# A change to a kernel

A Trainium2 kernel in Tile. Each change is traced through the code before it is run; then its result is given, and at the end why.

## The inputs

From the reference program:

~~~python
D_MODEL = 1024
BATCH = 1
SEQ = 256
DEPTH = 2
HEAD_DIM = 64
ATTN_BLOCK = 128
DIL_PATTERNS = ((128, 1), (512, 4), (2048, 16))
N_DIL = 3
DIL_HEADS = 6
CONV_WIDTH = 384
CONV_K = 3
NSA_Q_HEADS = 6
NSA_KV_HEADS = 2
NSA_GROUP = NSA_Q_HEADS // NSA_KV_HEADS
CMP_BLOCK = 32
CMP_STRIDE = 16
CMP_HIDDEN = 128
SEL_BLOCK = 64
N_SEL = 16
NSA_WINDOW = 512
N_NSA_BRANCH = 3
SWA_Q_HEADS = 6
SWA_KV_HEADS = 2
SWA_GROUP = SWA_Q_HEADS // SWA_KV_HEADS
SWA_WINDOW = 128
BRANCH_WIDTH = 384
N_BRANCH = 4
D_FF = 2816
N_EXPERTS = 8
TOP_K = 2
D_FF_EXPERT = 3584
PLE_DIM = 256
LN_EPS = 1e-5
ALPHA = (2 * DEPTH) ** 0.25
BETA = (8 * DEPTH) ** -0.25
NEG_INF = -1e30
DIL_WIDTH = N_DIL * DIL_HEADS * HEAD_DIM
NSA_KV_WIDTH = NSA_KV_HEADS * HEAD_DIM
SWA_KV_WIDTH = SWA_KV_HEADS * HEAD_DIM
N_IN = sum(COLUMN_SIZES)
kernel_name = 'hybrid_dilated_conv_nsa_swa_moe_deepnorm'
~~~

The reference program's inputs, by name, type and shape:

~~~text
x: float32 [1, 256, 1024]
p: float32 [2, 1, 256, 256]
w_in: float32 [2, 1024, 6418]
conv_w: float32 [2, 3, 384]
cmp_pos: float32 [2, 2, 32, 64]
cmp_w1: float32 [2, 2, 2048, 128]
cmp_b1: float32 [2, 2, 128]
cmp_w2: float32 [2, 2, 128, 64]
cmp_b2: float32 [2, 2, 64]
sinks: float32 [2, 6]
w_branch: float32 [2, 4, 384, 1024]
w_merge_gate: float32 [2, 4, 1024, 1024]
b_merge_gate: float32 [2, 4, 1024]
w_out: float32 [2, 1024, 1024]
ln_mix_g: float32 [2, 1024]
ln_mix_b: float32 [2, 1024]
ffn_w_gate: float32 [1, 1024, 2816]
ffn_w_up: float32 [1, 1024, 2816]
ffn_w_down: float32 [1, 2816, 1024]
w_router: float32 [1, 1024, 8]
b_router: float32 [1, 8]
moe_w_gate: float32 [1, 8, 1024, 3584]
moe_w_up: float32 [1, 8, 1024, 3584]
moe_w_down: float32 [1, 8, 3584, 1024]
ple_w: float32 [2, 256, 1024]
ple_gate_w: float32 [2, 1024, 1024]
ple_gate_b: float32 [2, 1024]
ln_ffn_g: float32 [2, 1024]
ln_ffn_b: float32 [2, 1024]
~~~

## The kernel

This version passes the check below. Parts that the changes do not touch are left out, as marked.

~~~python
from contextlib import ExitStack
import concourse.bass as bass
import concourse.tile as tile
from concourse import mybir
from concourse.masks import make_identity
F32 = mybir.dt.float32
F32R = mybir.dt.float32r
BF16 = mybir.dt.bfloat16
I32 = mybir.dt.int32
AF = mybir.ActivationFunctionType
ALU = mybir.AluOpType
AX = mybir.AxisListType
PSUM = bass.MemoryType.PSUM
P = 128
S = 256
NT = S // P
D = 1024
KD = D // P
DEPTH = 2
NF = 2816 // P
NE = 8
FE = 3584
NFB = FE // 512
NVC = 260
NV = 6 * NVC
WCOL = 4 * NVC
ALPHA = (2 * DEPTH) ** 0.25
EPS = 1e-5
BIG = 1e30
GELU_C = 0.7978845608028654
PP_CONV, PP_POS, PP_B1, PP_B2K, PP_BM, PP_N = 0, 9, 41, 43, 44, 76
RW_GM, RW_BM, RW_GF, RW_BF, RW_PB, RW_V2, RW_SK, RW_N = 0, 1024, 2048, 3072, 4096, 5120, 5184, 5190
def build(ctx, tc, d):
    nc = tc.nc
    v, sc, te, gp = nc.vector, nc.scalar, nc.tensor, nc.gpsimd
    sb = ctx.enter_context(tc.tile_pool(name="sb", bufs=1))
    NRAW, NWS = 7, 3
    def stile(shape, dt, tag, bufs=1, pool=sb):
        return pool.tile(shape, dt, tag=tag, name=tag, bufs=bufs)
    ident = stile([P, P], F32, "ident")
    make_identity(nc, ident)
    ones_bf = stile([P, P], BF16, "ones_bf")
    v.memset(ones_bf, 1.0)
    mhalf = stile([P, 2], F32, "mhalf")
    v.memset(mhalf, -0.5)
    def load(src, cols):
        raw = stile([P, WCOL], F32, "raw", NRAW)
        nc.sync.dma_start(raw[:, :cols], src)
        return raw
    def split_into(hi, lo, src):
        sc.copy(hi, src)
        v.tensor_tensor(lo, src, hi.bitcast(F32), ALU.subtract)
    def wsplit(src, cols):
        raw = load(src, cols)
        hi = stile([P, WCOL], F32R, "wh", NWS)
        lo = stile([P, WCOL], F32R, "wl", NWS)
        split_into(hi[:, :cols], lo[:, :cols], raw[:, :cols])
        return hi, lo
    def mm3(ps, a, b, asl, bsl, first, last):
        (ah, al), (bh, bl) = a, b
        te.matmul(ps, ah[asl], bh[bsl], start=first, stop=False)
        te.matmul(ps, ah[asl], bl[bsl], start=False, stop=False)
        te.matmul(ps, al[asl], bh[bsl], start=False, stop=last)
    def cs(c0, n):
        return (slice(None), slice(c0, c0 + n))
    def rows_tile(i, off, n, tag="row", bufs=2):
        t = stile([P, n], F32, tag, bufs)
        nc.sync.dma_start(t, d["rows"][i:i + 1, off:off + n].broadcast_to([P, n]))
        return t
    xt_h = stile([P, KD, S], F32R, "xth")
    xt_l = stile([P, KD, S], F32R, "xtl")
    x_tok = []
    def layer_norm(y, g, b, out):
        st = stile([P, 2, 6], F32, "lnst", 2)
        for c in range(2):
            v.bn_stats(st[:, c, :], y[:, c * 512:(c + 1) * 512])
        mv = stile([P, 2], F32, "lnmv", 2)
        v.bn_aggr(mv, st)
        r = stile([P, 2], F32, "lnr", 2)
        v.tensor_scalar(r[:, 0:1], mv[:, 1:2], EPS, None, ALU.add)
        gp.tensor_tensor(r[:, 1:2], r[:, 0:1], mhalf[:, 0:1], ALU.pow)
        v.tensor_scalar(out, y, mv[:, 0:1], r[:, 1:2], ALU.subtract, ALU.mult)
        v.tensor_tensor(out, out, g, ALU.mult)
        v.tensor_tensor(out, out, b, ALU.add)
    def to_xt(ps_pool, x, t, h, l):
        for q in range(2):
            ps = ps_pool.tile([P, 512], F32, tag="mm", name="mm", bufs=3)
            for c in range(4):
                k = 4 * q + c
                te.transpose(ps[:, c * P:(c + 1) * P], x[:, k * P:(k + 1) * P], ident)
            psv = ps.rearrange("p (c n) -> p c n", c=4)
            split_into(h[:, 4 * q:4 * q + 4, t * P:(t + 1) * P],
                       l[:, 4 * q:4 * q + 4, t * P:(t + 1) * P], psv)
    with tc.tile_pool(name="mixc", bufs=1) as cp, \
         tc.tile_pool(name="psa", bufs=1, space=PSUM) as pa:
        def mm_ps():
            return pa.tile([P, 512], F32, tag="mm", name="mm", bufs=3)
        def po_ps():
            return pa.tile([P, 512], F32, tag="po", name="po", bufs=1)
        def sc_ps():
            return pa.tile([P, 1024], F32, tag="sc", name="sc", bufs=2)
        for q in range(2):
            xr = stile([P, 4, S], F32, "x", 4)
            nc.sync.dma_start(xr, d["xt"][:, 4 * q:4 * q + 4, :])
            split_into(xt_h[:, 4 * q:4 * q + 4, :], xt_l[:, 4 * q:4 * q + 4, :], xr)
        for t in range(NT):
            xx = stile([P, D], F32, "x", 4)
            nc.sync.dma_start(xx, d["x"][t])
            x_tok.append(xx)
        ma0 = stile([P, 3, P], F32, "ma0", 1, cp)
        ma1 = stile([P, 3, S], F32, "ma1", 1, cp)
        mc1 = stile([P, S], F32, "mc1", 1, cp)
        md1 = stile([P, S], F32, "md1", 1, cp)
        mcmp = stile([P, 2, 16], F32, "mcmp", 1, cp)
        vis = stile([P, 1], F32, "vis", 1, cp)
        ii = stile([P, S], I32, "ii", 1, cp)
        ff = stile([P, S], F32, "ff", 1, cp)
        def keep(ap, n, base, step, cm, fill=BIG):
            gp.affine_select(ap, ap, pattern=[[step, n]], compare_op=ALU.is_ge, fill=fill, base=base,
                             channel_multiplier=cm)
        for m in (ma0, ma1, mc1, md1, mcmp):
            v.memset(m, 0.0)
        for g, mod in ((1, 4), (2, 16)):
            gp.iota(ii, pattern=[[-1, S]], base=S, channel_multiplier=1)
            v.tensor_scalar(ii, ii, mod - 1, None, ALU.bitwise_and)
            v.tensor_copy(ff, ii)
            v.tensor_scalar(ff, ff, 0.0, BIG, ALU.not_equal, ALU.mult)
            v.tensor_copy(ma0[:, g, :], ff[:, :P])
            v.tensor_copy(ma1[:, g, :], ff)
        for g in range(3):
            keep(ma0[:, g, :], P, 0, -1, 1)
            keep(ma1[:, g, :], S, P, -1, 1)
        keep(ma1[:, 0, :], S, 0, 1, -1)
        keep(mc1, S, P, -1, 1)
        keep(md1, S, P, -1, 1)
        keep(md1, S, -1, 1, -1)
        for t in range(NT):
            keep(mcmp[:, t, :], 16, t * P - 31, -16, 1)
        v.memset(vis, 1.0)
        keep(vis, 1, -31, 0, 1, fill=0.0)
        for i in range(DEPTH):
            with tc.tile_pool(name=f"mix{i}", bufs=1) as mp:
                pp = stile([P, PP_N], F32, "pp", 1, mp)
                nc.sync.dma_start(pp, d["pp"][i])
                bmh = stile([P, 32], F32, "bmh", 1, mp)
                v.tensor_scalar(bmh, pp[:, PP_BM:PP_BM + 32], 0.5, None, ALU.mult)
                small = rows_tile(i, RW_V2, RW_N - RW_V2, "small", 1)
                b2v = small[:, :64]
                nsk = stile([P, 6], F32, "nsk", 1, mp)
# ... lines 150 to 153 left out
                def zmm():
                    f = zidx[0]
                    zidx[0] += 1
                    w = wsplit(d["wz"][i, f], 1024)
                    ps = mm_ps()
                    for k in range(KD):
                        mm3(ps[:, :S], w, (xt_h, xt_l), cs(k * P, P), (slice(None), k), k == 0, k == KD - 1)
                    return ps
                def ztile(scale=None, tag="za", bufs=16, off=0, width=S):
                    ps = zmm()
                    z = stile([P, width], F32, tag, bufs, mp)
                    if scale is None:
                        v.tensor_copy(z[:, off:off + S], ps[:, :S])
                    else:
                        sc.mul(z[:, off:off + S], ps[:, :S], scale)
                    return z
                NSC = -0.125
                za = {}
                def z_a(j):
                    for g in range(3):
                        za["q", g, j] = ztile(NSC)
                        za["k", g, j] = ztile()
                vt = stile([P, NT, NV], F32, "vt", 1, mp)
                def z_v():
                    for c in range(6):
                        pst = [mm_ps() for _ in range(NT)]
                        for half in range(2):
                            w = wsplit(d["wv"][i, 2 * c + half], WCOL)
                            for kk in range(4):
                                k = 4 * half + kk
                                for t in range(NT):
                                    mm3(pst[t][:, :NVC], (xt_h, xt_l), w, (slice(None), k, slice(t * P, t * P + P)),
                                        cs(kk * NVC, NVC), k == 0, k == KD - 1)
                        for t in range(NT):
                            (sc.copy if t else v.tensor_copy)(vt[:, t, c * NVC:(c + 1) * NVC], pst[t][:, :NVC])
                def branch_out(ps, hi, lo, scale):
                    sc.mul(hi, ps, scale)
                    v.scalar_tensor_tensor(lo, ps, scale, hi.bitcast(F32), ALU.mult, ALU.subtract)
                def new_branch():
                    return [(stile([P, S], F32R, "brh", 9, mp), stile([P, S], F32R, "brl", 9, mp)) for _ in range(3)]
                def soft_tile():
                    return stile([P, 3 * S], F32, "ms", 2, mp)
                def pt_tile():
                    return stile([P, 3 * S], F32, "pt", 2, mp)
                def sm(n):
                    return stile([P, n], F32, f"sm{n}", 6, mp)
# ... lines 200 to 267 left out
                        f = stile([P, 2, 272], F32, "pt", 2, mp)
# ... lines 269 to 273 left out
                        g = stile([P, 16, 2, 16], F32, "ms", 2, mp)
# ... lines 275 to 317 left out
                def nsa_gates():
                    w = load(d["wgn"][i], KD * 18)
                    hi = stile([P, WCOL], F32R, "wh", NWS)
                    lo = stile([P, WCOL], F32R, "wl", NWS)
                    split_into(hi[:, :KD * 18], lo[:, :KD * 18], w[:, :KD * 18])
                    ps = mm_ps()
                    for k in range(KD):
                        mm3(ps[:18, :S], (hi, lo), (xt_h, xt_l), cs(k * 18, 18), (slice(None), k), k == 0, k == KD - 1)
                    gz = stile([18, S], F32, "gz", 1, mp)
                    sc.activation(gz, ps[:18, :S], AF.Tanh, scale=0.5)
                    ps = mm_ps()
                    gt = stile([P, NT, 3, 6], F32, "gtok", 1, mp)
                    for t in range(NT):
                        te.transpose(ps[:, t * 18:t * 18 + 18], gz[:, t * P:(t + 1) * P], ident[:18, :18])
                    v.tensor_scalar(gt.rearrange("p t b h -> p (t b h)"), ps[:, :36], 1.0, None, ALU.add)
                    v.tensor_scalar(gt[:, 0, 0, :], gt[:, 0, 0, :], vis, None, ALU.mult)
                    return gt
                def attn_c(br, zq, zs, zw, vc, gt):
                    for j in range(3):
                        for t in range(NT):
# ... lines 338 to 376 left out
                def conv(br):
                    for j in range(3):
                        gb, gc, hb = (ztile() for _ in range(3))
                        u = stile([P, S + 2], F32, "cu", 2, mp)
                        v.memset(u[:, 0:2], 0.0)
                        v.tensor_tensor(u[:, 2:], gc, hb, ALU.mult)
                        y = stile([P, S], F32, "cy", 2, mp)
                        cw = pp[:, PP_CONV + 3 * j:PP_CONV + 3 * j + 3]
                        v.tensor_scalar(y, u[:, 0:S], cw[:, 0:1], None, ALU.mult)
                        v.scalar_tensor_tensor(y, u[:, 1:S + 1], cw[:, 1:2], y, ALU.mult, ALU.add)
                        v.scalar_tensor_tensor(y, u[:, 2:S + 2], cw[:, 2:3], y, ALU.mult, ALU.add)
                        v.tensor_tensor(y, y, gb, ALU.mult)
                        branch_out(y, br[j][0], br[j][1], 0.5)
                merged = stile([P, KD, S], F32, "merged", 1, mp)
                m_split = [None] * KD
                def gates(m):
                    gs = []
                    for j in range(KD):
                        w = wsplit(d["wmg"][i, m, j], 1024)
                        ps = mm_ps()
                        for k in range(KD):
                            mm3(ps[:, :S], w, (xt_h, xt_l), cs(k * P, P), (slice(None), k), k == 0, k == KD - 1)
                        g = stile([P, S], F32, "gt", 10, mp)
                        sc.activation(g, ps[:, :S], AF.Tanh, bias=bmh[:, m * 8 + j:m * 8 + j + 1], scale=0.5)
                        gs.append(g)
                    return gs
                def merge(m, br, gs, first, last):
                    for jp in range(4):
                        w = wsplit(d["wbr"][i, m, jp], 768)
                        for j2 in range(2):
                            j = 2 * jp + j2
                            ps = mm_ps()
                            for k in range(3):
                                mm3(ps[:, :S], w, br[k], cs((j2 * 3 + k) * P, P), cs(0, S), k == 0, k == 2)
                            dst = merged[:, j, :] if first else gs[j]
                            v.scalar_tensor_tensor(dst, gs[j], 1.0, ps[:, :S], ALU.add, ALU.mult)
                            if not first:
                                gp.tensor_tensor(merged[:, j, :], merged[:, j, :], gs[j], ALU.add)
                            if last:
                                hi = stile([P, S], F32R, "za", 16, mp)
                                lo = stile([P, S], F32R, "za", 16, mp)
                                split_into(hi, lo, merged[:, j, :])
                                m_split[j] = (hi, lo)
# ... lines 420 to 429 left out
                sc.activation(zs[:, 0:16], psk[:, 0:16], AF.Identity, bias=pp[:, PP_B2K:PP_B2K + 1], scale=0.5)
                attn_a(2, br_a)
                zw = ztile(None, "zc", 8)
                zqc = [ztile(NSC, "zc", 8) for _ in range(3)]
                gt = nsa_gates()
                zk = ztile(None, "zc", 8)
                zqd = [ztile(NSC, "zc", 8) for _ in range(3)]
                gs = gates(0)
                merge(0, br_a, gs, True, False)
                br_c = new_branch()
                attn_c(br_c, zqc, zs, zw, vc, gt)
                br_d = new_branch()
                attn_d(br_d, zqd, zk)
                br_b = new_branch()
                conv(br_b)
                gs = gates(1)
                merge(1, br_b, gs, False, False)
                gs = gates(2)
                merge(2, br_c, gs, False, False)
                gs = gates(3)
                merge(3, br_d, gs, False, True)
                def tok_proj(pss, n, wsrc, act, tag=None):
                    for k in range(n):
                        w = wsplit(wsrc(k), 1024)
                        for t in range(NT):
                            for c in range(2):
                                a, sl = act(k, t)
                                mm3(pss[t][:, c * 512:(c + 1) * 512], a, w, sl, cs(c * 512, 512), k == 0, k == n - 1)
                pso = [sc_ps() for _ in range(NT)]
                tok_proj(pso, KD, lambda k: d["wo"][i, k], lambda k, t: (m_split[k], cs(t * P, P)))
                praw = stile([P, 2, S], F32, "praw", 1, mp)
                nc.sync.dma_start(praw, d["pt"][i])
                ph = stile([P, 2, S], F32R, "ph", 1, mp)
                pl = stile([P, 2, S], F32R, "pl", 1, mp)
                sc.mul(ph, praw, 0.5)
                v.scalar_tensor_tensor(pl, praw, 0.5, ph.bitcast(F32), ALU.mult, ALU.subtract)
                wp = [wsplit(d["wple"][i, k], 1024) for k in range(2)]
                pw = []
                for t in range(NT):
                    pw.append([])
                    for c in range(2):
                        ps = mm_ps()
                        for k in range(2):
                            mm3(ps, (ph, pl), wp[k], (slice(None), k, slice(t * P, t * P + P)), cs(c * 512, 512),
                                k == 0, k == 1)
                        o = stile([P, 512], F32, "ms" if c else "pt", 2, mp)
                        sc.copy(o, ps)
                        pw[t].append(o)
                g1 = rows_tile(i, RW_GM, D)
                b1 = rows_tile(i, RW_BM, D)
                x_new = []
                for t in range(NT):
                    xn = stile([P, D], F32, "x", 4)
                    v.scalar_tensor_tensor(xn, x_tok[t], ALPHA, pso[t], ALU.mult, ALU.add)
                    layer_norm(xn, g1, b1, xn)
                    to_xt(pa, xn, t, xt_h, xt_l)
                    x_new.append(xn)
                x_tok = x_new
                if i % 2 == 1:
                    route = moe_route(tc, d, stile, mm_ps, x_tok, xt_h, xt_l, split_into, mm3, ident, ones_bf)
                psg = [sc_ps() for _ in range(NT)]
                tok_proj(psg, KD, lambda k: d["wpg"][i, k],
                         lambda k, t: ((xt_h, xt_l), (slice(None), k, slice(t * P, t * P + P))))
                pb = rows_tile(i, RW_PB, D)
                res = []
                for t in range(NT):
                    u = stile([P, D], F32, "x", 4)
                    v.tensor_tensor(u, psg[t], pb, ALU.add)
                    sc.activation(u, u, AF.Tanh, scale=0.5)
                    for c in range(2):
                        cc = cs(c * 512, 512)
                        v.scalar_tensor_tensor(u[cc], u[cc], 1.0, pw[t][c], ALU.add, ALU.mult)
                    v.scalar_tensor_tensor(u, x_tok[t], ALPHA, u, ALU.mult, ALU.add)
                    res.append(u)
                if i % 2 == 0:
                    j = i // 2
                    psd = [sc_ps() for _ in range(NT)]
                    def gate_up(f):
                        pair = []
                        for nm in ("fg", "fu"):
                            w = wsplit(d[nm][j, f], 1024)
                            ps = mm_ps()
                            for k in range(KD):
                                mm3(ps[:, :S], w, (xt_h, xt_l), cs(k * P, P), (slice(None), k), k == 0, k == KD - 1)
                            pair.append(ps)
                        hs = stile([P, S], F32, "gt", 10, mp)
                        sc.activation(hs, pair[0][:, :S], AF.Silu)
                        v.tensor_tensor(hs, hs, pair[1][:, :S], ALU.mult)
                        hi = stile([P, S], F32R, "za", 16, mp)
                        lo = stile([P, S], F32R, "za", 16, mp)
                        split_into(hi, lo, hs)
                        return hi, lo
                    def down(f, h):
                        w = wsplit(d["fd"][j, f], 1024)
                        for t in range(NT):
                            for c in range(2):
                                mm3(psd[t][:, c * 512:(c + 1) * 512], h, w, cs(t * P, P), cs(c * 512, 512), f == 0,
                                    f == NF - 1)
                    prev = None
                    for f in range(NF):
                        h = gate_up(f)
                        if prev is not None:
                            down(f - 1, prev)
                        prev = h
                    down(NF - 1, prev)
                    g2 = rows_tile(i, RW_GF, D)
                    b2 = rows_tile(i, RW_BF, D)
                    x_new = []
                    for t in range(NT):
                        xn = res[t]
                        v.tensor_tensor(xn, xn, psd[t], ALU.add)
                        layer_norm(xn, g2, b2, xn)
                        to_xt(pa, xn, t, xt_h, xt_l)
                        x_new.append(xn)
                    x_tok = x_new
    moe(tc, d, stile, res, route, split_into, wsplit, mm3, ident)
    g2 = rows_tile(DEPTH - 1, RW_GF, D)
    b2 = rows_tile(DEPTH - 1, RW_BF, D)
    for t in range(NT):
        xn = res[t]
        layer_norm(xn, g2, b2, xn)
        nc.sync.dma_start(d["out"][t * P:(t + 1) * P, :], xn)
def moe_route(tc, d, stile, mm_ps, x_tok, xt_h, xt_l, split_into, mm3, ident, ones_bf):
    nc = tc.nc
    v, sc, te, gp = nc.vector, nc.scalar, nc.tensor, nc.gpsimd
    ut = stile([P, P], BF16, "ut")
    v.memset(ut, 1.0)
    gp.affine_select(ut, ut, pattern=[[1, P]], compare_op=ALU.is_gt, fill=0.0, base=0, channel_multiplier=-1)
    slots = stile([P, P], F32, "slots")
    gp.iota(slots, pattern=[[1, P]], base=0, channel_multiplier=0, allow_small_or_imprecise_dtypes=True)
# ... lines 560 to 566 left out
    ps = mm_ps()
# ... lines 568 to 572 left out
    ps = mm_ps()
# ... lines 574 to 579 left out
    gp.iota(idx, pattern=[[0, NT], [1, NE]], base=-NE, channel_multiplier=0, allow_small_or_imprecise_dtypes=True)
# ... lines 581 to 610 left out
    ps = mm_ps()
# ... lines 612 to 621 left out
    v.tensor_reduce(cmax, ps[:, 2 * NE:3 * NE], AX.X, ALU.max)
    cmi = stile([P, 1], I32, "cmi")
    v.tensor_copy(cmi, cmax)
    return dict(comb=comb, rank=rank, cmi=cmi, x=x_tok, slots=slots, idx=idx)
def moe(tc, d, stile, acc, r, split_into, wsplit, mm3, ident):
    nc = tc.nc
    v, sc, te, gp = nc.vector, nc.scalar, nc.tensor, nc.gpsimd
    comb, rank, slots = r["comb"], r["rank"], r["slots"]
    with tc.tile_pool(name="moe", bufs=1) as mp, tc.tile_pool(name="psb", bufs=1, space=PSUM) as pb:
        xh = stile([P, NT, D], F32R, "xh", 1, mp)
        xl = stile([P, NT, D], F32R, "xl", 1, mp)
        for t in range(NT):
            split_into(xh[:, t, :], xl[:, t, :], r["x"][t])
        def ax():
            return pb.tile([P, 512], F32, tag="ax", name="ax", bufs=2)
        def onehot(dst, rk):
            v.tensor_scalar(dst, slots, rk, None, ALU.is_equal)
        def gather(pm, n):
            eh = stile([P, KD, n], F32R, "xeh", 2, mp)
            el = stile([P, KD, n], F32R, "xel", 2, mp)
            for k in range(KD):
                ps = ax()
                for c, src in enumerate((xh, xl)):
                    for t in range(NT):
                        te.matmul(ps[:, c * n:(c + 1) * n], src[:, t, k * P:(k + 1) * P], pm[:, t, :],
                                  start=(t == 0), stop=(t == NT - 1))
                sc.copy(eh[:, k, :], ps[:, 0:n])
                v.tensor_copy(el[:, k, :], ps[:, n:2 * n])
            return eh, el
        def transpose_onehot(pm, off):
            pt = stile([P, S], F32R, "pt", 3, mp)
            ps = ax()
            for t in range(NT):
                te.transpose(ps[:, t * P:(t + 1) * P], pm[:, t, off:off + P].bitcast(F32), ident)
            sc.copy(pt, ps[:, :S])
            return pt
        def gate_up(xe, off, src, f):
            pg = pb.tile([P, 512], F32, tag="gu", name="gu", bufs=4)
            pu = pb.tile([P, 512], F32, tag="gu", name="gu", bufs=4)
            for kk in range(4):
                for nm, ps in (("mg", pg), ("mu", pu)):
                    w = wsplit(src(nm, f * 4 + kk), 1024)
                    for a in range(2):
                        k = 2 * kk + a
                        mm3(ps, xe, w, (slice(None), k, slice(off, off + P)), (slice(None), slice(a * 512, a * 512 + 512)),
                            k == 0, k == KD - 1)
            h = stile([P, 512], F32, "h", 2, mp)
            sc.activation(h, pg, AF.Silu)
            v.tensor_tensor(h, h, pu, ALU.mult)
            return h
        def down(dn, h, src, f):
            ps = ax()
            for a in range(4):
                te.transpose(ps[:, a * P:(a + 1) * P], h[:, a * P:(a + 1) * P], ident)
            hh = stile([P, 512], F32R, "hh", 2, mp)
            hl = stile([P, 512], F32R, "hl", 2, mp)
            split_into(hh, hl, ps)
            for a in range(4):
                n = 4 * f + a
                w = wsplit(src("md", n), 1024)
                for c in range(2):
                    mm3(dn[:, c * 512:(c + 1) * 512], (hh, hl), w, (slice(None), slice(a * P, a * P + P)),
                        (slice(None), slice(c * 512, c * 512 + 512)), n == 0, n == 4 * NFB - 1)
        def finish(dn, pt, wcol):
            yh = stile([P, D], F32R, "yh", 1, mp)
            yl = stile([P, D], F32R, "yl", 1, mp)
            for c in range(2):
                cc = (slice(None), slice(c * 512, c * 512 + 512))
                split_into(yh[cc], yl[cc], dn[cc])
            for t in range(NT):
                for c in range(2):
                    cc = (slice(None), slice(c * 512, c * 512 + 512))
                    ps = ax()
                    te.matmul(ps, pt[:, t * P:(t + 1) * P], yh[cc], start=True, stop=False)
                    te.matmul(ps, pt[:, t * P:(t + 1) * P], yl[cc], start=False, stop=True)
                    v.scalar_tensor_tensor(acc[t][cc], ps, wcol(t), acc[t][cc], ALU.mult, ALU.add)
        def new_dn():
            return pb.tile([P, D], F32, tag="dn", name="dn", bufs=1)
        def static_src(e):
            return lambda nm, n: d[nm][e, n]
        pending = None
        for ep in range(NE // 2):
            pm = stile([P, NT, 2 * P], F32R, "pm", 2, mp)
            for s in range(2):
                for t in range(NT):
                    onehot(pm[:, t, s * P:(s + 1) * P], rank[:, t, 2 * ep + s:2 * ep + s + 1])
            xe = gather(pm, 2 * P)
            for s in range(2):
                e = 2 * ep + s
                pt = transpose_onehot(pm, s * P)
                src = static_src(e)
                dn = None
                for f in range(NFB):
                    h = gate_up(xe, s * P, src, f)
                    if pending is not None:
                        pending()
                    if f == 0:
                        dn = new_dn()
                    def pending(dn=dn, h=h, src=src, f=f, pt=pt, e=e):
                        down(dn, h, src, f)
                        if f == NFB - 1:
                            finish(dn, pt, lambda t: comb[:, t, e:e + 1])
# ... lines 724 to 727 left out
        with tc.If(most > P):
            with tc.For_i(0, NE, 1) as e:
# ... lines 730 to 739 left out
                v.tensor_reduce(wc, prod, AX.X, ALU.add)
                pm = stile([P, NT, 2 * P], F32R, "pm", 2, mp)
                for t in range(NT):
                    onehot(pm[:, t, 0:P], rk[:, t:t + 1])
                xe = gather(pm[:, :, 0:P], P)
                pt = transpose_onehot(pm, 0)
                def src(nm, n):
                    return d[nm][bass.ds(e, 1), n].rearrange("o p c -> p (o c)")
                dn = new_dn()
                for f in range(NFB):
                    h = gate_up(xe, 0, src, f)
# ... lines 751 to 753 left out
def _layout(a):
    import numpy as np
    f = {k: np.asarray(x) for k, x in a.items()}
    def kt(w, n):
        *lead, k, m = w.shape
        return w.reshape(*lead, k // P, P, m).swapaxes(-3, -2).reshape(*lead, P, k // P * m)
    def ktiles(w):
        *lead, k, m = w.shape
        w = w.reshape(*lead, k // P, P, m // P, P)
        n = len(lead)
        w = w.transpose(*range(n), n + 2, n + 1, n, n + 3)
        return w.reshape(*lead, m // P, P, k)
# ... lines 766 to 772 left out
    def span(nm, c, n):
        return np.arange(off[nm] + c, off[nm] + c + n)
    def pair(nm, j):
        return np.concatenate([span(nm, j * 64, 64), span(nm, (3 + j) * 64, 64)])
    def za(j):
        return [span(nm, (g * 6 + 2 * j) * 64, P) for g in range(3) for nm in ("qa", "ka")]
    feats = za(0) + za(1) + za(2)
# ... lines 780 to 812 left out
    for nm, src in (("mg", "moe_w_gate"), ("mu", "moe_w_up")):
# ... lines 814 to 832 left out
def kernel(**inputs):
# ... lines 834 to 839 left out
    for k, a in arrays.items():
        d[k] = nc.dram_tensor(f"in_{k}", a.shape, mybir.dt.from_np(a.dtype), kind="ExternalInput").ap()
    d["out"] = nc.dram_tensor("out_0", (S, D), F32, kind="ExternalOutput").ap()
# ... lines 843 to 847 left out
~~~

## The check

Each version is built for the chip and then run in the instruction-level simulator with its race detector on. The run must end, and the outputs must be finite and agree with the reference within bounds. A version can fail by a data race, a semaphore race, a deadlock, NaN or inf, wrong values, a read of memory that it has not written, or a refusal by the build. The simulator fills memory that was never written with NaN and refuses most reads of bytes that still belong to an earlier tile. Tile gives a tile its slot at its first write; tiles of one tag take their slots in the order in which the code first writes them, while other ready work may be reordered; a deadlock over slots is found when the kernel is built.

## Change 1, to the kernel above

~~~diff
--- before.py
+++ after.py
@@ -34,7 +34,7 @@
     nc = tc.nc
     v, sc, te, gp = nc.vector, nc.scalar, nc.tensor, nc.gpsimd
     sb = ctx.enter_context(tc.tile_pool(name="sb", bufs=1))
-    NRAW, NWS = 7, 3
+    NRAW, NWS, NGT = 5, 4, 14
     def stile(shape, dt, tag, bufs=1, pool=sb):
         return pool.tile(shape, dt, tag=tag, name=tag, bufs=bufs)
     ident = stile([P, P], F32, "ident")
@@ -63,6 +63,18 @@
         te.matmul(ps, al[asl], bh[bsl], start=False, stop=last)
     def cs(c0, n):
         return (slice(None), slice(c0, c0 + n))
+    def tok_proj(pss, n, wsrc, act, lag):
+        ws = {}
+        for k0 in range(n + lag):
+            for t in range(NT):
+                k = k0 - t * lag
+                if not 0 <= k < n:
+                    continue
+                if k not in ws:
+                    ws[k] = wsplit(wsrc(k), 1024)
+                for c in range(2):
+                    a, sl = act(k, t)
+                    mm3(pss[t][:, c * 512:(c + 1) * 512], a, ws[k], sl, cs(c * 512, 512), k == 0, k == n - 1)
     def rows_tile(i, off, n, tag="row", bufs=2):
         t = stile([P, n], F32, tag, bufs)
         nc.sync.dma_start(t, d["rows"][i:i + 1, off:off + n].broadcast_to([P, n]))
@@ -70,29 +82,29 @@
     xt_h = stile([P, KD, S], F32R, "xth")
     xt_l = stile([P, KD, S], F32R, "xtl")
     x_tok = []
-    def layer_norm(y, g, b, out):
+    def layer_norm(y, g, b, fill, done=None):
         st = stile([P, 2, 6], F32, "lnst", 2)
         for c in range(2):
+            fill(c)
             v.bn_stats(st[:, c, :], y[:, c * 512:(c + 1) * 512])
         mv = stile([P, 2], F32, "lnmv", 2)
         v.bn_aggr(mv, st)
         r = stile([P, 2], F32, "lnr", 2)
-        v.tensor_scalar(r[:, 0:1], mv[:, 1:2], EPS, None, ALU.add)
+        gp.tensor_scalar(r[:, 0:1], mv[:, 1:2], EPS, None, ALU.add)
         gp.tensor_tensor(r[:, 1:2], r[:, 0:1], mhalf[:, 0:1], ALU.pow)
-        v.tensor_scalar(out, y, mv[:, 0:1], r[:, 1:2], ALU.subtract, ALU.mult)
-        v.tensor_tensor(out, out, g, ALU.mult)
-        v.tensor_tensor(out, out, b, ALU.add)
-    def to_xt(ps_pool, x, t, h, l):
-        for q in range(2):
-            ps = ps_pool.tile([P, 512], F32, tag="mm", name="mm", bufs=3)
-            for c in range(4):
-                k = 4 * q + c
-                te.transpose(ps[:, c * P:(c + 1) * P], x[:, k * P:(k + 1) * P], ident)
-            psv = ps.rearrange("p (c n) -> p c n", c=4)
-            split_into(h[:, 4 * q:4 * q + 4, t * P:(t + 1) * P],
-                       l[:, 4 * q:4 * q + 4, t * P:(t + 1) * P], psv)
-    with tc.tile_pool(name="mixc", bufs=1) as cp, \
-         tc.tile_pool(name="psa", bufs=1, space=PSUM) as pa:
+        v.scalar_tensor_tensor(y, y, mv[:, 0:1], g, ALU.subtract, ALU.mult)
+        for c in range(2):
+            cc = cs(c * 512, 512)
+            v.scalar_tensor_tensor(y[cc], y[cc], r[:, 1:2], b[cc], ALU.mult, ALU.add)
+            if done is not None:
+                done(c)
+    def to_xt(ps, x, t, q):
+        for c in range(4):
+            k = 4 * q + c
+            te.transpose(ps[:, c * P:(c + 1) * P], x[:, k * P:(k + 1) * P], ident)
+        split_into(xt_h[:, 4 * q:4 * q + 4, t * P:(t + 1) * P], xt_l[:, 4 * q:4 * q + 4, t * P:(t + 1) * P],
+                   ps.rearrange("p (c n) -> p c n", c=4))
+    with tc.tile_pool(name="psa", bufs=1, space=PSUM) as pa:
         def mm_ps():
             return pa.tile([P, 512], F32, tag="mm", name="mm", bufs=3)
         def po_ps():
@@ -101,45 +113,43 @@
             return pa.tile([P, 1024], F32, tag="sc", name="sc", bufs=2)
         for q in range(2):
             xr = stile([P, 4, S], F32, "x", 4)
-            nc.sync.dma_start(xr, d["xt"][:, 4 * q:4 * q + 4, :])
-            split_into(xt_h[:, 4 * q:4 * q + 4, :], xt_l[:, 4 * q:4 * q + 4, :], xr)
-        for t in range(NT):
-            xx = stile([P, D], F32, "x", 4)
-            nc.sync.dma_start(xx, d["x"][t])
-            x_tok.append(xx)
-        ma0 = stile([P, 3, P], F32, "ma0", 1, cp)
-        ma1 = stile([P, 3, S], F32, "ma1", 1, cp)
-        mc1 = stile([P, S], F32, "mc1", 1, cp)
-        md1 = stile([P, S], F32, "md1", 1, cp)
-        mcmp = stile([P, 2, 16], F32, "mcmp", 1, cp)
-        vis = stile([P, 1], F32, "vis", 1, cp)
-        ii = stile([P, S], I32, "ii", 1, cp)
-        ff = stile([P, S], F32, "ff", 1, cp)
-        def keep(ap, n, base, step, cm, fill=BIG):
-            gp.affine_select(ap, ap, pattern=[[step, n]], compare_op=ALU.is_ge, fill=fill, base=base,
-                             channel_multiplier=cm)
-        for m in (ma0, ma1, mc1, md1, mcmp):
-            v.memset(m, 0.0)
-        for g, mod in ((1, 4), (2, 16)):
-            gp.iota(ii, pattern=[[-1, S]], base=S, channel_multiplier=1)
-            v.tensor_scalar(ii, ii, mod - 1, None, ALU.bitwise_and)
-            v.tensor_copy(ff, ii)
-            v.tensor_scalar(ff, ff, 0.0, BIG, ALU.not_equal, ALU.mult)
-            v.tensor_copy(ma0[:, g, :], ff[:, :P])
-            v.tensor_copy(ma1[:, g, :], ff)
-        for g in range(3):
-            keep(ma0[:, g, :], P, 0, -1, 1)
-            keep(ma1[:, g, :], S, P, -1, 1)
-        keep(ma1[:, 0, :], S, 0, 1, -1)
-        keep(mc1, S, P, -1, 1)
-        keep(md1, S, P, -1, 1)
-        keep(md1, S, -1, 1, -1)
-        for t in range(NT):
-            keep(mcmp[:, t, :], 16, t * P - 31, -16, 1)
-        v.memset(vis, 1.0)
-        keep(vis, 1, -31, 0, 1, fill=0.0)
+            for a in range(0, 4, 2):
+                k = 4 * q + a
+                nc.sync.dma_start(xr[:, a:a + 2, :], d["xt"][:, k:k + 2, :])
+                split_into(xt_h[:, k:k + 2, :], xt_l[:, k:k + 2, :], xr[:, a:a + 2, :])
         for i in range(DEPTH):
             with tc.tile_pool(name=f"mix{i}", bufs=1) as mp:
+                ma0 = stile([P, 3, P], F32, "ma0", 1, mp)
+                ma1 = stile([P, 3, S], F32, "ma1", 1, mp)
+                mc1 = stile([P, S], F32, "mc1", 1, mp)
+                md1 = stile([P, S], F32, "md1", 1, mp)
+                mcmp = stile([P, 2, 16], F32, "mcmp", 1, mp)
+                vis = stile([P, 1], F32, "vis", 1, mp)
+                ii = stile([P, S], I32, "ii", 1, mp)
+                ff = stile([P, S], F32, "ff", 1, mp)
+                def keep(ap, n, base, step, cm, fill=BIG):
+                    gp.affine_select(ap, ap, pattern=[[step, n]], compare_op=ALU.is_ge, fill=fill, base=base,
+                                     channel_multiplier=cm)
+                for m in (ma0, ma1, mc1, md1, mcmp):
+                    v.memset(m, 0.0)
+                for g, mod in ((1, 4), (2, 16)):
+                    gp.iota(ii, pattern=[[-1, S]], base=S, channel_multiplier=1)
+                    v.tensor_scalar(ii, ii, mod - 1, None, ALU.bitwise_and)
+                    v.tensor_copy(ff, ii)
+                    v.tensor_scalar(ff, ff, 0.0, BIG, ALU.not_equal, ALU.mult)
+                    v.tensor_copy(ma0[:, g, :], ff[:, :P])
+                    v.tensor_copy(ma1[:, g, :], ff)
+                for g in range(3):
+                    keep(ma0[:, g, :], P, 0, -1, 1)
+                    keep(ma1[:, g, :], S, P, -1, 1)
+                keep(ma1[:, 0, :], S, 0, 1, -1)
+                keep(mc1, S, P, -1, 1)
+                keep(md1, S, P, -1, 1)
+                keep(md1, S, -1, 1, -1)
+                for t in range(NT):
+                    keep(mcmp[:, t, :], 16, t * P - 31, -16, 1)
+                v.memset(vis, 1.0)
+                keep(vis, 1, -31, 0, 1, fill=0.0)
                 pp = stile([P, PP_N], F32, "pp", 1, mp)
                 nc.sync.dma_start(pp, d["pp"][i])
                 bmh = stile([P, 32], F32, "bmh", 1, mp)
@@ -396,7 +406,7 @@
                         ps = mm_ps()
                         for k in range(KD):
                             mm3(ps[:, :S], w, (xt_h, xt_l), cs(k * P, P), (slice(None), k), k == 0, k == KD - 1)
-                        g = stile([P, S], F32, "gt", 10, mp)
+                        g = stile([P, S], F32, "gt", NGT, mp)
                         sc.activation(g, ps[:, :S], AF.Tanh, bias=bmh[:, m * 8 + j:m * 8 + j + 1], scale=0.5)
                         gs.append(g)
                     return gs
@@ -434,8 +444,6 @@
                 gt = nsa_gates()
                 zk = ztile(None, "zc", 8)
                 zqd = [ztile(NSC, "zc", 8) for _ in range(3)]
-                gs = gates(0)
-                merge(0, br_a, gs, True, False)
                 br_c = new_branch()
                 attn_c(br_c, zqc, zs, zw, vc, gt)
                 br_d = new_branch()
@@ -443,20 +451,22 @@
                 br_b = new_branch()
                 conv(br_b)
                 gs = gates(1)
-                merge(1, br_b, gs, False, False)
+                merge(1, br_b, gs, True, False)
+                gs = gates(0)
+                merge(0, br_a, gs, False, False)
                 gs = gates(2)
                 merge(2, br_c, gs, False, False)
                 gs = gates(3)
                 merge(3, br_d, gs, False, True)
-                def tok_proj(pss, n, wsrc, act, tag=None):
-                    for k in range(n):
-                        w = wsplit(wsrc(k), 1024)
-                        for t in range(NT):
-                            for c in range(2):
-                                a, sl = act(k, t)
-                                mm3(pss[t][:, c * 512:(c + 1) * 512], a, w, sl, cs(c * 512, 512), k == 0, k == n - 1)
+                if i == 0:
+                    for t in range(NT):
+                        xx = stile([P, D], F32, "x", 4)
+                        nc.sync.dma_start(xx, d["x"][t])
+                        x_tok.append(xx)
+                rows = [rows_tile(i, o, D) for o in (RW_GM, RW_BM)]
                 pso = [sc_ps() for _ in range(NT)]
-                tok_proj(pso, KD, lambda k: d["wo"][i, k], lambda k, t: (m_split[k], cs(t * P, P)))
+                tok_proj(pso, KD, lambda k: d["wo"][i, k], lambda k, t: (m_split[k], cs(t * P, P)), 2)
+            with tc.tile_pool(name=f"chan{i}", bufs=1) as mp:
                 praw = stile([P, 2, S], F32, "praw", 1, mp)
                 nc.sync.dma_start(praw, d["pt"][i])
                 ph = stile([P, 2, S], F32R, "ph", 1, mp)
@@ -472,25 +482,24 @@
                         for k in range(2):
                             mm3(ps, (ph, pl), wp[k], (slice(None), k, slice(t * P, t * P + P)), cs(c * 512, 512),
                                 k == 0, k == 1)
-                        o = stile([P, 512], F32, "ms" if c else "pt", 2, mp)
+                        o = stile([P, 512], F32, "hl" if c else "hh", 2, mp)
                         sc.copy(o, ps)
                         pw[t].append(o)
-                g1 = rows_tile(i, RW_GM, D)
-                b1 = rows_tile(i, RW_BM, D)
                 x_new = []
                 for t in range(NT):
                     xn = stile([P, D], F32, "x", 4)
-                    v.scalar_tensor_tensor(xn, x_tok[t], ALPHA, pso[t], ALU.mult, ALU.add)
-                    layer_norm(xn, g1, b1, xn)
-                    to_xt(pa, xn, t, xt_h, xt_l)
+                    def fill(c):
+                        cc = cs(c * 512, 512)
+                        v.scalar_tensor_tensor(xn[cc], x_tok[t][cc], ALPHA, pso[t][cc], ALU.mult, ALU.add)
+                    layer_norm(xn, *rows, fill, lambda c: to_xt(po_ps() if c else mm_ps(), xn, t, c))
                     x_new.append(xn)
                 x_tok = x_new
                 if i % 2 == 1:
                     route = moe_route(tc, d, stile, mm_ps, x_tok, xt_h, xt_l, split_into, mm3, ident, ones_bf)
+                pb = rows_tile(i, RW_PB, D)
                 psg = [sc_ps() for _ in range(NT)]
                 tok_proj(psg, KD, lambda k: d["wpg"][i, k],
-                         lambda k, t: ((xt_h, xt_l), (slice(None), k, slice(t * P, t * P + P))))
-                pb = rows_tile(i, RW_PB, D)
+                         lambda k, t: ((xt_h, xt_l), (slice(None), k, slice(t * P, t * P + P))), 0)
                 res = []
                 for t in range(NT):
                     u = stile([P, D], F32, "x", 4)
@@ -504,6 +513,7 @@
                 if i % 2 == 0:
                     j = i // 2
                     psd = [sc_ps() for _ in range(NT)]
+                    LAG = 4
                     def gate_up(f):
                         pair = []
                         for nm in ("fg", "fu"):
@@ -512,43 +522,48 @@
                             for k in range(KD):
                                 mm3(ps[:, :S], w, (xt_h, xt_l), cs(k * P, P), (slice(None), k), k == 0, k == KD - 1)
                             pair.append(ps)
-                        hs = stile([P, S], F32, "gt", 10, mp)
+                        hs = stile([P, S], F32, "hs", 2, mp)
                         sc.activation(hs, pair[0][:, :S], AF.Silu)
                         v.tensor_tensor(hs, hs, pair[1][:, :S], ALU.mult)
-                        hi = stile([P, S], F32R, "za", 16, mp)
-                        lo = stile([P, S], F32R, "za", 16, mp)
+                        hi = stile([P, S], F32R, "fh", LAG + 3, mp)
+                        lo = stile([P, S], F32R, "fl", LAG + 3, mp)
                         split_into(hi, lo, hs)
                         return hi, lo
-                    def down(f, h):
-                        w = wsplit(d["fd"][j, f], 1024)
-                        for t in range(NT):
-                            for c in range(2):
-                                mm3(psd[t][:, c * 512:(c + 1) * 512], h, w, cs(t * P, P), cs(c * 512, 512), f == 0,
-                                    f == NF - 1)
-                    prev = None
-                    for f in range(NF):
-                        h = gate_up(f)
-                        if prev is not None:
-                            down(f - 1, prev)
-                        prev = h
-                    down(NF - 1, prev)
-                    g2 = rows_tile(i, RW_GF, D)
-                    b2 = rows_tile(i, RW_BF, D)
+                    hs, wd = {}, {}
+                    def down(f, t):
+                        if not 0 <= f < NF:
+                            return
+                        if t == 0:
+                            raw = load(d["fd"][j, f], 1024)
+                            wd[f] = [stile([P, D], F32R, n, LAG + 2, mp) for n in ("dh", "dl")]
+                            split_into(*wd[f], raw[:, :D])
+                        for c in range(2):
+                            mm3(psd[t][:, c * 512:(c + 1) * 512], hs[f], wd[f], cs(t * P, P), cs(c * 512, 512),
+                                f == 0, f == NF - 1)
+                    for f in range(NF + 1 + LAG):
+                        if f < NF:
+                            hs[f] = gate_up(f)
+                        if f == NF:
+                            rows = [rows_tile(i, o, D) for o in (RW_GF, RW_BF)]
+                        down(f - 1, 0)
+                        down(f - 1 - LAG, 1)
                     x_new = []
                     for t in range(NT):
                         xn = res[t]
-                        v.tensor_tensor(xn, xn, psd[t], ALU.add)
-                        layer_norm(xn, g2, b2, xn)
-                        to_xt(pa, xn, t, xt_h, xt_l)
+                        def fill(c):
+                            cc = cs(c * 512, 512)
+                            v.tensor_tensor(xn[cc], xn[cc], psd[t][cc], ALU.add)
+                        layer_norm(xn, *rows, fill, lambda c: to_xt(po_ps() if c else mm_ps(), xn, t, c))
                         x_new.append(xn)
                     x_tok = x_new
-    moe(tc, d, stile, res, route, split_into, wsplit, mm3, ident)
-    g2 = rows_tile(DEPTH - 1, RW_GF, D)
-    b2 = rows_tile(DEPTH - 1, RW_BF, D)
-    for t in range(NT):
-        xn = res[t]
-        layer_norm(xn, g2, b2, xn)
-        nc.sync.dma_start(d["out"][t * P:(t + 1) * P, :], xn)
+                else:
+                    moe(tc, d, mp, stile, res, route, split_into, load, (NRAW, NWS), mm3, ident, (pa, mm_ps, po_ps, sc_ps),
+                        (xt_h, xt_l))
+                    rows = [rows_tile(i, o, D) for o in (RW_GF, RW_BF)]
+                    for t in range(NT):
+                        xn = res[t]
+                        layer_norm(xn, *rows, lambda c: None, lambda c: nc.sync.dma_start(
+                            d["out"][t * P:(t + 1) * P, c * 512:(c + 1) * 512], xn[:, c * 512:(c + 1) * 512]))
 def moe_route(tc, d, stile, mm_ps, x_tok, xt_h, xt_l, split_into, mm3, ident, ones_bf):
     nc = tc.nc
     v, sc, te, gp = nc.vector, nc.scalar, nc.tensor, nc.gpsimd
@@ -623,22 +638,42 @@
     cmi = stile([P, 1], I32, "cmi")
     v.tensor_copy(cmi, cmax)
     return dict(comb=comb, rank=rank, cmi=cmi, x=x_tok, slots=slots, idx=idx)
-def moe(tc, d, stile, acc, r, split_into, wsplit, mm3, ident):
+def moe(tc, d, mp, stile, acc, r, split_into, load, bufs, mm3, ident, ps_pools, xt):
     nc = tc.nc
     v, sc, te, gp = nc.vector, nc.scalar, nc.tensor, nc.gpsimd
     comb, rank, slots = r["comb"], r["rank"], r["slots"]
-    with tc.tile_pool(name="moe", bufs=1) as mp, tc.tile_pool(name="psb", bufs=1, space=PSUM) as pb:
+    pa, mm_ps, po_ps, sc_ps = ps_pools
+    NRAW, NWS = bufs
+    NMR = 12
+    count = [0]
+    def wsplit(src, cols):
+        n = count[0] % (NMR + NRAW)
+        count[0] += 1
+        if n < NMR:
+            raw = stile([P, D], F32, "mraw", NMR, mp)
+            nc.sync.dma_start(raw, src)
+        else:
+            raw = load(src, D)
+        hi = stile([P, WCOL], F32R, "wh", NWS)
+        lo = stile([P, WCOL], F32R, "wl", NWS)
+        split_into(hi[:, :D], lo[:, :D], raw[:, :D])
+        return hi, lo
+    if True:
         xh = stile([P, NT, D], F32R, "xh", 1, mp)
         xl = stile([P, NT, D], F32R, "xl", 1, mp)
         for t in range(NT):
             split_into(xh[:, t, :], xl[:, t, :], r["x"][t])
         def ax():
-            return pb.tile([P, 512], F32, tag="ax", name="ax", bufs=2)
+            return sc_ps()
         def onehot(dst, rk):
             v.tensor_scalar(dst, slots, rk, None, ALU.is_equal)
-        def gather(pm, n):
-            eh = stile([P, KD, n], F32R, "xeh", 2, mp)
-            el = stile([P, KD, n], F32R, "xel", 2, mp)
+        def gather(pm, n, odd):
+            if odd:
+                eh = stile([P, KD, n], F32R, "xth")
+                el = stile([P, KD, n], F32R, "xtl")
+            else:
+                eh = stile([P, KD, n], F32R, "xeh", 1, mp)
+                el = stile([P, KD, n], F32R, "xel", 1, mp)
             for k in range(KD):
                 ps = ax()
                 for c, src in enumerate((xh, xl)):
@@ -656,8 +691,8 @@
             sc.copy(pt, ps[:, :S])
             return pt
         def gate_up(xe, off, src, f):
-            pg = pb.tile([P, 512], F32, tag="gu", name="gu", bufs=4)
-            pu = pb.tile([P, 512], F32, tag="gu", name="gu", bufs=4)
+            pg = mm_ps()
+            pu = mm_ps()
             for kk in range(4):
                 for nm, ps in (("mg", pg), ("mu", pu)):
                     w = wsplit(src(nm, f * 4 + kk), 1024)
@@ -670,7 +705,7 @@
             v.tensor_tensor(h, h, pu, ALU.mult)
             return h
         def down(dn, h, src, f):
-            ps = ax()
+            ps = po_ps()
             for a in range(4):
                 te.transpose(ps[:, a * P:(a + 1) * P], h[:, a * P:(a + 1) * P], ident)
             hh = stile([P, 512], F32R, "hh", 2, mp)
@@ -683,20 +718,22 @@
                     mm3(dn[:, c * 512:(c + 1) * 512], (hh, hl), w, (slice(None), slice(a * P, a * P + P)),
                         (slice(None), slice(c * 512, c * 512 + 512)), n == 0, n == 4 * NFB - 1)
         def finish(dn, pt, wcol):
-            yh = stile([P, D], F32R, "yh", 1, mp)
-            yl = stile([P, D], F32R, "yl", 1, mp)
+            yh = stile([P, D], F32R, "x", 4)
+            yl = stile([P, D], F32R, "x", 4)
             for c in range(2):
                 cc = (slice(None), slice(c * 512, c * 512 + 512))
                 split_into(yh[cc], yl[cc], dn[cc])
             for t in range(NT):
                 for c in range(2):
                     cc = (slice(None), slice(c * 512, c * 512 + 512))
-                    ps = ax()
+                    if c == 0:
+                        pss = ax()
+                    ps = pss[cc]
                     te.matmul(ps, pt[:, t * P:(t + 1) * P], yh[cc], start=True, stop=False)
                     te.matmul(ps, pt[:, t * P:(t + 1) * P], yl[cc], start=False, stop=True)
                     v.scalar_tensor_tensor(acc[t][cc], ps, wcol(t), acc[t][cc], ALU.mult, ALU.add)
         def new_dn():
-            return pb.tile([P, D], F32, tag="dn", name="dn", bufs=1)
+            return sc_ps()
         def static_src(e):
             return lambda nm, n: d[nm][e, n]
         pending = None
@@ -705,7 +742,7 @@
             for s in range(2):
                 for t in range(NT):
                     onehot(pm[:, t, s * P:(s + 1) * P], rank[:, t, 2 * ep + s:2 * ep + s + 1])
-            xe = gather(pm, 2 * P)
+            xe = gather(pm, 2 * P, ep % 2 == 1)
             for s in range(2):
                 e = 2 * ep + s
                 pt = transpose_onehot(pm, s * P)
@@ -741,7 +778,7 @@
                 pm = stile([P, NT, 2 * P], F32R, "pm", 2, mp)
                 for t in range(NT):
                     onehot(pm[:, t, 0:P], rk[:, t:t + 1])
-                xe = gather(pm[:, :, 0:P], P)
+                xe = gather(pm[:, :, 0:P], P, False)
                 pt = transpose_onehot(pm, 0)
                 def src(nm, n):
                     return d[nm][bass.ds(e, 1), n].rearrange("o p c -> p (o c)")
~~~

### Trace

1. The hunks, in order.
- `NRAW, NWS, NGT = 5, 4, 14`: slot counts of tags "raw", "wh"/"wl", "gt".
- `tok_proj` moves up and gains `lag`: several "wh"/"wl" tiles are live at once.
- `layer_norm` works in place with `fill`/`done`, the EPS add moves to GpSimd; `to_xt` takes a PSUM tile; pool `mixc` goes.
- The `xt` load is split in pairs; the masks move into `mix{i}`.
- "gt" gets 14 slots.
- `gates(0)`/`merge(0, br_a)` move behind `attn_c`, `attn_d`, `conv`; `merge(1)` becomes first. Tags "brh", "brl".
- The `x` load moves; `rows` come earlier; pool `chan{i}` opens; `pw` uses "hh"/"hl".
- `fill`/`done` closures use "mm" and "po"; `pb` moves before `psg`.
- The dense FFN gets `LAG = 4` and tags "hs", "fh", "fl", "dh", "dl".
- `moe` runs inside `chan1` and `psa`: "mraw", `ax` and `new_dn` on "sc", `gate_up` on "mm", `down` on "po", odd gathers on "xth"/"xtl", `yh`/`yl` on "x".

2. Branch tiles, the writers. `new_branch` returns three pairs, `stile([P, S], F32R, "brh", 9, mp)` and the same for "brl": three tiles per call on a tag of 9 slots. The line that creates `br_a` is left out, but `attn_a(2, br_a)` writes it and `merge(0, br_a, ...)` reads `br[k]` for k = 0, 1, 2, so it holds three pairs like the others. Four branches per layer make 12 tiles on 9 slots.

3. Branch tiles, old order. `br_a` took 3 slots, `merge(0, br_a, gs, True, False)` read them all, and they were released. Then `br_c`, `br_d`, `br_b` took 3 each. Peak 9, exactly the constant 9 of the passing code. This also confirms the count of step 2.

4. Branch tiles, new order. Can the tenth tile get a slot?
- `br_a`: tiles 1 to 3, written by `attn_a`.
- `br_c`: tiles 4 to 6, written by `attn_c`.
- `br_d`: tiles 7 to 9, written by `attn_d`.
- `br_b`: tile 10, first written by `branch_out(y, br[j][0], br[j][1], 0.5)` in `conv`, j = 0. No slot is free.

A slot frees only when a merge has read a branch. The readers in code order are `merge(1, br_b)`, `merge(0, br_a)`, `merge(2, br_c)`, `merge(3, br_d)`. The diff leaves `bufs` at 9.

5. Can reordering run `merge(0)` ahead of `conv` and free `br_a`? A tile `br_a[k]` is read in every j of 0 to 7, so release needs all 8 groups of `merge(0)`. Each takes `ps = mm_ps()` on tag "mm", 3 slots. Tiles of one tag are first written in code order, and the 8 "mm" tiles of `merge(1)` stand earlier. Their first write is `mm3(ps[:, :S], w, br[k], ...)` with `first` true at k = 0, which reads `br_b[0]`. So the first matmul of `merge(0)` follows the first matmul of `merge(1)`, which waits on the write of `br_b[0]`, which waits on a slot.

6. A second tie, independent of the order rule. In `merge(0)`, now not first, `gp.tensor_tensor(merged[:, j, :], merged[:, j, :], gs[j], ALU.add)` reads `merged[:, j, :]`, written by `merge(1)` from a PSUM result that needs `br_b`. `gates(0)` also takes "gt" tiles 9 to 16 after the 8 of `gates(1)`; with 14 slots, tiles 15 and 16 need a release by `merge(1)`. Group j = 6 of `merge(0)` can therefore not be evacuated. `merge(2)` and `merge(3)` need `gates(2)`, `gates(3)`, which are further back on the same tag. No branch is ever released: the cycle is write `br_b[0]` → slot of "brh" → last read of `br_a`, `br_c` or `br_d` → `merge(1)` → write `br_b[0]`. It holds in layer 0 on every schedule.

7. Space, which could refuse the build earlier. PSUM: "mm" 3 banks, "po" 1, "sc" 2 × 2 = 8 banks, unchanged, and `psb` is gone. SBUF `sb`: raw + wh + wl was 7 + 6 = 13 tiles of 1040 × 4 = 4160 B and is 5 + 8 = 13 now. In the mix phase "gt" grows by 4 KiB, the masks only change pool, and `praw`, `ph`, `pl` (6 KiB) leave: no net growth.
- Printed part of `sb`: 54,080 B, "x" 16 KiB, "row" 8 KiB, `xth`/`xtl` 16 KiB, about 94 KiB.
- `chan0`: 6 + 8 (hh, hl) + 2 (hs) + 14 (fh, fl) + 48 (dh, dl, 6 × 4 KiB each) = 78 KiB.
- `chan1`: 6 + 8 + 48 (mraw) + 16 (xh, xl) + 16 (xeh, xel) + 4 (pm) + 3 (pt) + 4 (h) = 105 KiB, plus 94 gives about 199 KiB against about 208 KiB usable by the Trainium skill, "SBUF — State Buffer". Small tiles of `moe_route` and `moe` are in left-out lines; the printed total fits.

8. `tok_proj` with lag 2, n = 8. k0 = 0, 1: t = 0 only. k0 = 2: t = 0 loads `ws[2]`, t = 1 reads `ws[0]`: three pairs live on 4 slots. k0 = 8, 9: t = 1 does k = 6, 7. Each `pss[t]` half is its own bank, start at k = 0, stop at k = 7. Sound.

9. Dense FFN lag. `hs[f]` is last read by `down(f - 1 - LAG, 1)` at trip f + 5, so 6 are live on 7 slots. `wd[f]` is written at trip f + 1 and last read at trip f + 5: 5 live on 6. The last trip, f = 26, runs `down(21, 1)` with stop. `rows` at f = 22 take the two "row" slots after the earlier `rows` pair and `pb` are consumed. Nothing blocks here.

10. `layer_norm`: (y − mean)·g, then ·rstd + b equals the old formula. `fill(c)` writes each half before `bn_stats` reads it. The GpSimd `tensor_scalar` touches `r` and `mv`, both SBUF, which is legal. `fill` has one PSUM input. `x_tok` is loaded at `i == 0` before its first read in `fill`; "x" then holds 2 + 2 tiles on 4 slots, the `xr` being released.

11. `moe`, later faults. `dn` holds one "sc" slot and `ax` cycles the other. In `gather`, `sc.copy(eh..., ps[:, 0:n])` and `v.tensor_copy(el..., ps[:, n:2 * n])` share bank 0 of one tile, serialized by Tile per bank. `yh`, `yl` need two "x" slots while `res` holds two; the other two belong to `r["x"]`, last read by the `xh`/`xl` split in printed code. The odd gather takes the single "xth" slot after the `wpg` projection's last read; shape [P, 8, 256] matches. How the `tc.If` body gets slots on outer tags depends on left-out lines.

12. Weighing. The "brh"/"brl" cycle of steps 4 to 6 is certain, rests on printed lines, and is a slot deadlock that the build finds while scheduling layer 0. An SBUF refusal is possible only through unseen tiles of `sb` or `chan1` and ranks below. The forecast is a deadlock at the first `branch_out` of `conv`.

Verdict before the run: it deadlocks (chance of passing: 3 in 100).

### Result

The version deadlocked.

~~~text
DeadlockException: Deadlock detected!
Tile row_4676 (needed by I-4677, InstDMACopy from kernel.py::80) is waiting for a slot of tag 'row' (without tag= or offset=, a tile's tag is its name) of pool 'sb' (bufs=2); all of that tag's slots are held by row_4412, row_4414.
Tile cy_2841 (needed by I-2842, InstTensorScalarPtr from kernel.py::395) is waiting for a slot of tag 'cy' (without tag= or offset=, a tile's tag is its name) of pool 'mix0' (bufs=2); all of that tag's slots are held by cy_2623, cy_2732.
Tile wh_3226 (needed by I-3228, InstTensorCopy from kernel.py::51) is waiting for a slot of tag 'wh' (without tag= or offset=, a tile's tag is its name) of pool 'sb' (bufs=4); all of that tag's slots are held by wh_3114, wh_3142, wh_3170, wh_3198.
Tile raw_3389 (needed by I-3390, InstDMACopy from kernel.py::48) is waiting for a slot of tag 'raw' (without tag= or offset=, a tile's tag is its name) of pool 'sb' (bufs=5); all of that tag's slots are held by raw_3224, raw_3257, raw_3290, raw_3323, raw_3356.
Tile brh_2515 (needed by I-2628, InstActivation from kernel.py::200) is waiting for a slot of tag 'brh' (without tag= or offset=, a tile's tag is its name) of pool 'mix0' (bufs=9); all of that tag's slots are held by brh_1915, brh_1917, brh_1919, brh_2299, brh_2301, brh_2303, brh_944, brh_946, brh_948.
If the tiles on a line above must be live at the same time, raise bufs= for their tag or give some of them another tag.
  line 880, in kernel: with tile.TileContext(nc) as tc, ExitStack() as ctx:
~~~

## Trying a fix

Steps 4 and 5 hold: brh_2515 of `mix0`, needed by I-2628, is the tenth tile and nine hold bufs=9. `br_b` needs six slots before `merge(1)`; "za" can supply them, six plus three `ztile` results on 16, without more SBUF.

~~~diff
--- before.py
+++ after.py
@@ -200,6 +200,6 @@
                     sc.mul(hi, ps, scale)
                     v.scalar_tensor_tensor(lo, ps, scale, hi.bitcast(F32), ALU.mult, ALU.subtract)
-                def new_branch():
-                    return [(stile([P, S], F32R, "brh", 9, mp), stile([P, S], F32R, "brl", 9, mp)) for _ in range(3)]
+                def new_branch(h="brh", l="brl", n=9):
+                    return [(stile([P, S], F32R, h, n, mp), stile([P, S], F32R, l, n, mp)) for _ in range(3)]
                 def soft_tile():
                     return stile([P, 3 * S], F32, "ms", 2, mp)
@@ -449,5 +449,5 @@
                 br_d = new_branch()
                 attn_d(br_d, zqd, zk)
-                br_b = new_branch()
+                br_b = new_branch("za", "za", 16)
                 conv(br_b)
                 gs = gates(1)
~~~

"brh" and "brl" now serve only `br_a`, `br_c` and `br_d`, nine tiles each. `conv` needs at most nine "za" slots at once, and `merge(1)` releases its six before `merge(3)` fills all 16 for `m_split`. SBUF does not grow. The risk is a left-out tile held long on "za", or a later fault in `chan1` or the `tc.If` body that the deadlock hid. The printed counts favour a pass. Chance of passing: 77 in 100.

The patched version passed the check.

The run confirms that the nine slots each of "brh" and "brl" were the only blockage and that no later fault fails this check; the patched version was not run on a chip. The patch cures the fault and keeps the new merge order. It gives up spare "za" slots between `conv` and `merge(1)`. That `brh_2515` is the tenth tile, and that "za" had room, rested partly on left-out lines. Twelve slots per tag should do too, if `mix0` and `mix1` have 6 KiB more per partition; the left-out lines hide whether the space is there.

## Why change 1 failed

The rule comes from the code and the message: tiles of one tag that must be live together need as many slots. In the old kernel `merge(0, br_a, gs, True, False)` stood ahead of `br_c`, `br_d` and `br_b` and could release `br_a` without waiting on `br_b`, so 9 slots sufficed.

On a chip. The build stops while the instructions are being ordered, so no program exists and nothing reaches a chip.

The trace in hindsight. Step 4 decided it, with tile 10 on 9 slots; step 5 closed the escape by reordering. The count for `br_a` rested on a left-out line, and the nine holders confirm it.

Step 6 is false in "independent of the order rule". The GpSimd add reads neither `br_a` nor PSUM, and the 8 "gt" tiles of `gates(0)` fit 14 slots unless the 8 of `gates(1)` come first. The message shows an earlier tie on the 4 "wh" slots, which the trace missed.

The trace named no second certain fault. The patched version keeps `chan1` and `moe`, which settles the space doubt of steps 7 and 12 for the build and the `tc.If` doubt of step 11 for the check.

To carry over. When a change moves the last reader of a group of tiles behind the writers of later tiles on the same tag, recount the tiles live at once against `bufs`. Then test whether the reader that would free a slot stands behind one that needs the waiting tile.
